# A change to a kernel

A Trainium2 kernel in raw Bass. Each change is traced through the code before it is run; then its result is given, and at the end why.

## The inputs

From the reference program:

~~~python
D_MODEL = 1024
BATCH = 1
SEQ = 512
DEPTH = 2
N_MIXERS = 2
N_HEADS = 16
HEAD_DIM = D_MODEL // N_HEADS
Q_BLOCK = 128
SGU_CHUNK = 128
SGU_WIDTH = 2 * D_MODEL
SGU_GROUPS = 16
SGU_GROUP_DIM = SGU_WIDTH // SGU_GROUPS
FFN_HIDDEN = ((8 * D_MODEL // 3 + 255) // 256) * 256
N_ATTN_LAYERS = (DEPTH + 1) // 2
N_SGU_LAYERS = DEPTH // 2
NORM_EPS = 1e-6
LN_EPS = 1e-5
kernel_name = "fox_gmlp_interleaved_hybrid"
_drawn_inputs = setup_inputs
def setup_inputs(seed: int = 0) -> dict:
    key = jax.random.key(seed)
    ks = jax.random.split(key, 20)
    f32 = jnp.float32
    D = D_MODEL
    def nrm(k, shape, fan_in):
        return jax.random.normal(k, shape, f32) * (fan_in ** -0.5)
    def gain(k, shape):
        return 1.0 + 0.05 * jax.random.normal(k, shape, f32)
    x = jax.random.normal(ks[0], (BATCH, SEQ, D), f32)
    mixer_norm_w = gain(ks[1], (DEPTH, D))
    attn_w_in = nrm(ks[2], (N_ATTN_LAYERS, D, 3 * D + N_HEADS), D)
    attn_b_f = jax.random.uniform(ks[3], (N_ATTN_LAYERS, N_HEADS), f32, 1.0, 6.0)
    attn_w_out = nrm(ks[4], (N_ATTN_LAYERS, D, D), D)
    sgu_w_in = nrm(ks[5], (N_SGU_LAYERS, D, 2 * SGU_WIDTH), D)
    sgu_ln_g = gain(ks[6], (N_SGU_LAYERS, SGU_WIDTH))
    sgu_ln_b = 0.02 * jax.random.normal(ks[7], (N_SGU_LAYERS, SGU_WIDTH), f32)
    sgu_w_s = nrm(ks[8], (N_SGU_LAYERS, SGU_GROUPS, SGU_CHUNK, SGU_CHUNK), SGU_CHUNK)
    sgu_b_s = 1.0 + 0.1 * jax.random.normal(ks[9], (N_SGU_LAYERS, SGU_GROUPS, SGU_CHUNK), f32)
    sgu_w_out = nrm(ks[10], (N_SGU_LAYERS, SGU_WIDTH, D), SGU_WIDTH)
    ffn_norm_w = gain(ks[11], (DEPTH, D))
    ffn_w_in = nrm(ks[12], (DEPTH, D, 2 * FFN_HIDDEN), D)
    ffn_w_out = nrm(ks[13], (DEPTH, FFN_HIDDEN, D), FFN_HIDDEN)
    final_norm_w = gain(ks[14], (D,))
    return {"x": x, "mixer_norm_w": mixer_norm_w, "attn_w_in": attn_w_in,
            "attn_b_f": attn_b_f, "attn_w_out": attn_w_out, "sgu_w_in": sgu_w_in,
            "sgu_ln_g": sgu_ln_g, "sgu_ln_b": sgu_ln_b, "sgu_w_s": sgu_w_s,
            "sgu_b_s": sgu_b_s, "sgu_w_out": sgu_w_out, "ffn_norm_w": ffn_norm_w,
            "ffn_w_in": ffn_w_in, "ffn_w_out": ffn_w_out, "final_norm_w": final_norm_w}
def setup_inputs(seed=0):
    import zlib
    import numpy as np
    out = dict(_drawn_inputs(seed))
    spreads = {}
    factors = {'sgu_ln_g': 3.29, 'sgu_ln_b': 8.0}
    for name, (base, spread) in spreads.items():
        noise = np.random.default_rng([zlib.crc32(name.encode()), seed]).standard_normal(out[name].shape)
        drawn = base * np.exp(spread * noise) if base else spread * noise
        out[name] = __import__('jax').numpy.asarray(drawn.astype(out[name].dtype))
    for name, factor in factors.items():
        out[name] = (out[name] * factor).astype(out[name].dtype)
    return out
~~~

## The kernel

This version passes the check below. Parts that the changes do not touch are left out, as marked.

~~~python
from contextlib import ExitStack
import concourse.bass as bass
from concourse import mybir
F32 = mybir.dt.float32
F32R = mybir.dt.float32r
ALU = mybir.AluOpType
ACT = mybir.ActivationFunctionType
P = 128
T = 512
D = 1024
KD = D // P
TT = T // P
H = 16
HD = D // H
PAIRS = H // 2
STEPS = 2 * TT
G = 16
GW = 2 * D
F = 2816
KF = F // P
KG = GW // P
CW = 256
KC = 8
NORM_EPS = 1e-6
LN_EPS = 1e-5
MASKED = 3.0e38
HALF = (slice(0, HD), slice(HD, P))
PHASES = [("v", 4, 8), ("qk", 8, 16), ("ao", 4, 8), ("in0", 22, 44), ("out0", 12, 8),
          ("sv", 8, 16), ("su", 8, 16), ("so", 8, 8), ("in1", 22, 44), ("out1", 12, 8)]
CHUNK0, TILE0 = {}, {}
# ... lines 31 to 35 left out
CHUNKS = _c
RES0 = {"ao": 0, "out0": 8, "so": 16, "out1": 24}
NORM_ROW = {0: 0, 1: 16, 2: 8, 3: 24}
class Count:
    def __init__(self, sem):
        self.sem, self.n, self.turn = sem, 0, 0
    def inc(self, ins):
        ins.then_inc(self.sem, 1)
        self.n += 1
        return self.now()
    def now(self):
        return self.turn + self.n
class Loop:
    def __init__(self, eng, first, end, own=()):
        self.eng, self.first, self.end, self.own = eng, first, end, own
    def __enter__(self):
        self.fori = self.eng.Fori(self.first, self.end)
        self.i = self.fori.__enter__()
        self.start = [c.n for c, _ in self.own]
        for c, rise in self.own:
            c.turn = (self.i - self.first) * rise
        return self.i
    def __exit__(self, *a):
        out = self.fori.__exit__(*a)
        for (c, rise), n in zip(self.own, self.start):
            assert a[0] is not None or c.n - n == rise, (c.sem, c.n - n, rise)
            c.n, c.turn = n + rise * (self.end - self.first), 0
        return out
def ge(eng, sem, value):
    if not isinstance(value, int) or value > 0:
        eng.wait_ge(sem, value)
def wait_tile(eng, e, first_done, pair, w_used, chunk):
    if e == 0:
        eng.wait_ge(first_done, pair + 1)
    else:
        eng.wait_ge(w_used, chunk + 1)
def trunk_kernel(nc, x, mixer_norm_w, attn_w_in, attn_b_f, attn_w_out, sgu_w_in, sgu_ln_g, sgu_ln_b,
                 sgu_w_s, sgu_b_s, sgu_w_out, ffn_norm_w, ffn_w_in, ffn_w_out, final_norm_w, out):
    ctx = ExitStack()
    with ctx:
        top = [32 + nc.sbuf_base]
        def at(name, shape, dt, offset):
            return nc.alloc_sbuf_tensor_at(name, shape, dt, offset=offset)
        def place(name, shape, dt=F32):
            size = 4
            for s in shape[1:]:
                size *= s
            t = at(name, shape, dt, top[0])
            top[0] += -(-size // 32) * 32
            return t
        def sem(name):
            return ctx.enter_context(nc.semaphore(name))
        top[0] = -(-top[0] // 32) * 32
        xT = place("xT", [P, KD, T])
        xh_at = top[0]
        xh = place("xh", [P, KD, T], F32R)
        xl_at = top[0]
        xl = place("xl", [P, KD, T], F32R)
# ... lines 94 to 96 left out
        tmp = place("tmp", [P, 4, T])
# ... lines 98 to 100 left out
        ident = place("ident", [P, P])
        ones = place("ones", [P, P])
        nw = place("nw", [P, 32])
# ... lines 104 to 111 left out
        V = place("V", [P, TT, D])
# ... lines 113 to 115 left out
        x_tok = at("x_tok", [P, TT, D], F32, o_at)
# ... lines 117 to 126 left out
        S = place("S", [P, 2, T])
        E = place("E", [P, 2, T])
        ET = place("ET", [P, 2, T])
# ... lines 130 to 158 left out
        c_dram = nc.dram_tensor("c_scratch", (H, T), F32).ap()
        bank = [ctx.enter_context(nc.psum_tensor(f"bank{b}", [P, T], F32)) for b in range(8)]
# ... lines 161 to 163 left out
        x_loaded = [sem(f"x_loaded{t}") for t in range(TT)]
# ... lines 165 to 171 left out
        ln_loaded = [sem("ln_loaded0"), sem("ln_loaded1")]
        fw_loaded = sem("fw_loaded")
        stored = sem("stored")
        w_hi = sem("w_hi")
        w_lo = sem("w_lo")
        w_used = sem("w_used")
        wf_hi = sem("wf_hi")
        wf_lo = sem("wf_lo")
        first_done = sem("first_done")
        tile_free = sem("tile_free")
        xsq_done = sem("xsq_done")
        x_turned = sem("x_turned")
        nw_turned = sem("nw_turned")
        nw_ready = sem("nw_ready")
        x_done = sem("x_done")
        xh_done = sem("xh_done")
        xl_done = sem("xl_done")
        sq_done = sem("sq_done")
        sq_added = sem("sq_added")
        summed = sem("summed")
        mean_done = sem("mean_done")
        std_done = sem("std_done")
        r_done = sem("r_done")
        spread = sem("spread")
        rms_done = sem("rms_done")
# ... lines 197 to 243 left out
            "qk": attn_w_in[0].rearrange("(k p) n -> p k n", p=P),
            "ao": attn_w_out[0].rearrange("(k p) n -> p k n", p=P),
            "in0": ffn_w_in[0].rearrange("(k p) n -> p k n", p=P),
            "out0": ffn_w_out[0].rearrange("(k p) n -> p k n", p=P),
            "sv": sgu_w_in[0].rearrange("(k p) n -> p k n", p=P),
            "su": sgu_w_in[0].rearrange("(k p) n -> p k n", p=P),
            "so": sgu_w_out[0].rearrange("(k p) n -> p k n", p=P),
            "in1": ffn_w_in[1].rearrange("(k p) n -> p k n", p=P),
            "out1": ffn_w_out[1].rearrange("(k p) n -> p k n", p=P),
        }
        def apart(eng):
            eng.sem_inc(passed[eng.engine], 1)
        block = ctx.enter_context(nc.Block())
        @block.sync
        def _(sp):
            for t in range(TT):
                sp.dma_start(x_tok[:, t, :], x[0, t * P:(t + 1) * P, :]).then_inc(x_loaded[t], 16)
            def load(slot, n, parts):
                ge(sp, w_lo, n - 1)
                for dst, src in parts:
                    sp.dma_start(dst, src).then_inc(w_loaded[slot], 16)
            def whole(phase, slot, n, col, k0=0, ks=KC):
                h = ks // 2
                load(slot, n, [(raw[:, slot, 0:h, :], w_view[phase][:, k0:k0 + h, bass.ds(col, CW)]),
                               (raw[:, slot, h:ks, :], w_view[phase][:, k0 + h:k0 + ks, bass.ds(col, CW)])])
            for c in range(4):
                whole("v", c % 2, c, 2 * D + c * CW)
                if c == 1:
                    sp.wait_ge(wf_cleared, 1)
                    sp.dma_start(wf[:, :, 0:H], w_view["v"][:, :, 3 * D:3 * D + H]).then_inc(wf_loaded, 16)
                    sp.dma_start(bf[:, :], attn_b_f.rearrange("l (h a) -> (l h) a", a=1)).then_inc(wf_loaded, 16)
            def load_qk(p, slot):
                w = w_view["qk"]
                load(slot, CHUNK0["qk"] + p, [(raw[:, slot, :, 0:P], w[:, :, bass.ds(p * P, P)]),
                                              (raw[:, slot, :, P:CW], w[:, :, bass.ds(p * P + D, P)])])
            def load_c(p, slot):
                ge(sp, s_shifted, STEPS * (p - 1))
                sp.dma_start(c_bc[:, slot, :, :], c_dram[bass.ds(p * 2, 2), :].partition_broadcast(P))\
                    .then_inc(c_loaded[slot], 16)
            load_qk(0, 0)
# ... lines 284 to 293 left out
            def stream(phase, turns, body, first=0):
                with Loop(sp, first, turns) as i:
                    body(i, CHUNK0[phase])
            def columns(phase, col0=0):
                def body(i, n0):
                    for b in range(2):
                        whole(phase, b, i * 2 + (n0 + b), i * (2 * CW) + (col0 + b * CW))
                return body
            def ffn_in(phase):
                def body(i, n0):
                    for b in range(2):
                        whole(phase, b, i * 2 + (n0 + b), i * CW + b * F)
                return body
            def deep(phase, cuts):
                def body(i, n0):
                    n = 0
                    for b in range(2):
                        k0 = 0
                        for ks in cuts:
                            whole(phase, n % 2, i * (2 * len(cuts)) + (n0 + n), i * (2 * CW) + b * CW, k0, ks)
                            k0 += ks
                            n += 1
                return body
# ... lines 317 to 319 left out
            columns("sv", GW)(0, CHUNK0["sv"])
            sp.wait_ge(w_used, CHUNK0["sv"])
            sp.dma_start(ws[:, :, :], sgu_w_s[0].rearrange("g t s -> t g s")).then_inc(ws_loaded, 16)
            stream("sv", 4, columns("sv", GW), 1)
            def load_ln(c, slot):
                ge(sp, gated, 2 * (c - 1))
                for dst, src in ((gbc, sgu_ln_g[0:1, bass.ds(c * CW, CW)]), (bbc, sgu_ln_b[0:1, bass.ds(c * CW, CW)]),
                                 (sbc, sgu_b_s.rearrange("l g t -> l (g t)")[:, bass.ds(c * CW, CW)])):
                    sp.dma_start(dst[:, slot, :], src.partition_broadcast(P)).then_inc(ln_loaded[slot], 16)
# ... lines 329 to 346 left out
        def _(pool):
            step = Count(pool_step)
            nc.gpsimd.memset(ones[:, :], 1.0).then_inc(consts, 1)
            for e, value in enumerate((NORM_EPS, LN_EPS, 1.0)):
                nc.gpsimd.memset(eps[:, e:e + 1], value).then_inc(consts, 1)
            step.inc(nc.gpsimd.memset(ident[:, :], 0.0))
            step.inc(nc.gpsimd.memset(mask32[:, :], 0.0))
            nc.gpsimd.memset(wf[:, :, :], 0.0).then_inc(wf_cleared, 1)
            pool.wait_ge(pool_step, step.now())
            nc.gpsimd.affine_select(out=ident[:, :], in_=ident[:, :], compare_op=ALU.not_equal, fill=1.0, base=0,
                                    pattern=[[-1, P]], channel_multiplier=1).then_inc(consts, 1)
            nc.gpsimd.affine_select(out=mask32[:, :], in_=mask32[:, :], compare_op=ALU.is_ge, fill=MASKED, base=0,
                                    pattern=[[-1, P]], channel_multiplier=1).then_inc(consts, 1)
            def clear_sum(norm):
                ge(pool, summed, norm - 1)
                step.inc(nc.gpsimd.memset(sqsum[:, :], 0.0))
                pool.wait_ge(pool_step, step.now())
            def add_square(r, slot):
                pool.wait_ge(sq_done, r + 1)
                ge(pool, sq_added, r)
                nc.gpsimd.tensor_tensor(sqsum[:, :], sqsum[:, :], sq[:, slot, :], ALU.add).then_inc(sq_added, 1)
            def sum_pass(name, norm):
                clear_sum(norm)
                for b in range(2):
                    add_square(RES0[name] + b, b)
                with Loop(pool, 1, KD // 2) as i:
                    for b in range(2):
                        add_square(i * 2 + (RES0[name] + b), b)
            def ffn(layer):
                with Loop(pool, 0, KF // 2) as i:
                    for b in range(2):
                        pool.wait_ge(silu_done, i * 2 + (layer * KF + b + 1))
                        nc.gpsimd.tensor_tensor(tmp[:, b, :], tmp[:, b, :], rms[:, :], ALU.mult).then_inc(gr_done, 1)
            sum_pass("ao", 1)
            ffn(0)
            sum_pass("out0", 2)
            pool.wait_ge(ws_loaded, 16)
            nc.gpsimd.affine_select(out=ws[:, :, :], in_=ws[:, :, :], compare_op=ALU.is_ge, fill=0.0, base=0,
                                    pattern=[[0, G], [-1, P]], channel_multiplier=1).then_inc(ws_masked, 1)
            def gains(c, slot):
                pool.wait_ge(vc_done, (c + 1) * TT)
                pool.wait_ge(ln_loaded[slot], c * 24 + (48 - 24 * slot))
                for g in range(2):
                    v = vt[:, bass.ds(c * 2 + g, 1), :, :].rearrange("p a t d -> p (a t) d")
                    gain = gbc[:, slot, g * P:(g + 1) * P].unsqueeze(1).broadcast_to([P, TT, P])
                    bias = bbc[:, slot, g * P:(g + 1) * P].unsqueeze(1).broadcast_to([P, TT, P])
                    step.inc(nc.gpsimd.tensor_tensor(v, v, gain, ALU.mult))
                    pool.wait_ge(pool_step, step.now())
                    apart(pool)
                    nc.gpsimd.tensor_tensor(v, v, bias, ALU.add).then_inc(vn_done, 1)
            with Loop(pool, 0, 4, own=[(step, 4)]) as i:
                for b in range(2):
                    gains(i * 2 + b, b)
            sum_pass("so", 3)
            ffn(1)
            clear_sum(4)
            for k in range(KD - 1):
                add_square(k + RES0["out1"], k % 2)
        @block.scalar
        def _(act):
            def upper(slot, n, ks=KC, parts=1):
                for _ in upper_parts(slot, n, ks, parts):
                    pass
            def upper_parts(slot, n, ks=KC, parts=1):
                act.wait_ge(w_loaded[slot], n * 16 + (32 - 16 * slot))
                ge(act, w_used, n - 1)
                for q in range(parts):
                    k0, k1 = ks * q // parts, ks * (q + 1) // parts
                    ins = nc.scalar.activation(wh[:, slot, k0:k1, :], raw[:, slot, k0:k1, :], ACT.Copy)
                    if q == parts - 1:
                        ins.then_inc(w_hi, 1)
                    yield
            def residual(name, k, slot, norm):
                r = k + RES0[name]
                act.wait_ge(tile_free, k + (TILE0[name] + 1))
                if norm < 4:
                    w = nw[:, bass.ds(k + NORM_ROW[norm], 1)]
                    nc.scalar.activation(xh[:, bass.ds(k, 1), :].rearrange("p a t -> p (a t)"),
                                         xT[:, bass.ds(k, 1), :].rearrange("p a t -> p (a t)"),
                                         ACT.Copy, scale=w).then_inc(xh_done, 1)
                ge(act, sq_added, r - 1)
                apart(act)
                nc.scalar.activation(sq[:, slot, :], xT[:, bass.ds(k, 1), :].rearrange("p a t -> p (a t)"),
                                     ACT.Square).then_inc(sq_done, 1)
            def norm_root(norm):
                act.wait_ge(mean_done, norm + 1)
                nc.scalar.activation(cols[:, 0, :], cols[:, 1, :], ACT.Sqrt).then_inc(std_done, 1)
            def norm_rows(n):
                act.wait_ge(spread, n + 1)
                nc.scalar.activation(rms[:, :], ps_s[0][:, :], ACT.Copy).then_inc(rms_done, 1)
            act.dma_start(nw_rows[0:16, :], mixer_norm_w.rearrange("i (k p) -> (i k) p", p=P)).then_inc(nw_loaded, 16)
            act.dma_start(nw_rows[16:32, :], ffn_norm_w.rearrange("i (k p) -> (i k) p", p=P)).then_inc(nw_loaded, 16)
            act.wait_ge(consts, 6)
            for t in range(TT):
                act.wait_ge(x_loaded[t], 16)
                if t > 0:
                    act.wait_ge(xsq_done, t)
                nc.scalar.activation(tmp[:, 0:2, :].rearrange("p a t -> p (a t)"), x_tok[:, t, :], ACT.Square,
                                     accum_out=xsq[:, t:t + 1]).then_inc(xsq_done, 1)
            norm_root(0)
            upper(0, 0)
            act.wait_ge(nw_ready, 1)
            for k in range(KD):
                act.wait_ge(x_turned, k + 1)
                nc.scalar.activation(xh[:, k, :], bank[k][:, :], ACT.Copy, scale=nw[:, k:k + 1]).then_inc(xh_done, 1)
            for k in range(1, KD):
                if k == 2:
                    upper(1, 1)
                act.wait_ge(xl_done, k + 1)
                nc.scalar.activation(xT[:, k, :], bank[k][:, :], ACT.Copy).then_inc(x_done, 1)
            norm_rows(0)
            act.wait_ge(wf_loaded, 32)
            nc.scalar.activation(wfh[:, :, :], wf[:, :, :], ACT.Copy).then_inc(wf_hi, 1)
            nc.scalar.activation(mask[:, :], mask32[:, :], ACT.Copy).then_inc(identr_done, 1)
            nc.scalar.activation(identr[:, :], ident[:, :], ACT.Copy).then_inc(identr_done, 1)
            upper(0, 2)
            upper(1, 3)
            act.wait_ge(fz_done, 1)
            nc.scalar.activation(fa[:, :], fa[:, :], ACT.Exp, scale=-1.0).then_inc(fe_done, 1)
            act.wait_ge(fe_done, 1)
            nc.scalar.activation(fa[:, :], fa[:, :], ACT.Ln, bias=eps[0:H, 2:3]).then_inc(fe_done, 1)
            upper(0, 4)
            upper(1, 5)
            def exps(p, s, b):
                i, n = s % TT, (s % TT + 1) * P
                S0 = p * STEPS + s
                act.wait_ge(s_shifted, S0 + 1)
                ge(act, et_done, S0 - 1)
                nc.scalar.activation(E[:, s % 2, 0:n], S[:, s % 2, 0:n], ACT.Exp, bias=smin[:, s % 2:s % 2 + 1],
                                     scale=-1.0, accum_out=rsum[:, b, s:s + 1]).then_inc(e_done, 1)
            def copy_turned(p, s):
                n = (s % TT + 1) * P
                S0 = p * STEPS + s
                act.wait_ge(et_done, S0 + 1)
                ge(act, pv_done, S0 - 1)
                nc.scalar.activation(ET[:, s % 2, 0:n], ps_t[:, 0:n], ACT.Copy).then_inc(et_ready, 1)
            def out_upper(p):
                act.wait_ge(o_turned, p + 1)
                nc.scalar.activation(oh[:, bass.ds(p, 1), :].rearrange("p a t -> p (a t)"), ps_t[:, :], ACT.Copy)\
                    .then_inc(oh_done, 1)
            def queries_upper(p, b):
                act.wait_ge(tile_free, p * 2 + (TILE0["qk"] + 1))
                for a in range(2):
                    r = HALF[a]
                    ins = nc.scalar.activation(q_both[r, b, a, :], tmp[r, 0, :], ACT.Copy)
                ins.then_inc(qh_done, 1)
            def keys_upper(p, a, b):
                act.wait_ge(tile_free, p * 2 + (TILE0["qk"] + 2))
                for half in HALF:
                    ins = nc.scalar.activation(k_both[half, b, a, :], tmp[HALF[a], 1, :], ACT.Copy)
                ins.then_inc(kh_done, 1)
# ... lines 498 to 527 left out
                def half(i):
                    for n in range(per):
                        if n % len(cuts) == len(cuts) - 1:
                            if name == "ao":
                                upper(n % 2, i * per + (CHUNK0[name] + n + 2))
                            for e in range(2):
                                k = i * 4 + (n // len(cuts) * 2 + e)
                                residual(name, k, e, norm)
                        size = cuts[(n + 2) % len(cuts)] if n + 2 < per else KC
                        if name != "ao":
                            upper(n % 2, i * per + (CHUNK0[name] + n + 2), size)
# ... lines 539 to 544 left out
            def ffn_in(name, layer, norm):
                norm_root(norm)
                norm_rows(norm)
                with Loop(act, 0, KF // 2) as j:
                    for e in range(2):
                        act.wait_ge(tile_free, j * 4 + (TILE0[name] + e + 1))
                        nc.scalar.activation(tmp[:, e, :], tmp[:, e, :], ACT.Silu).then_inc(silu_done, 1)
                    upper(0, j * 2 + (CHUNK0[name] + 2))
                    for e in range(2):
                        act.wait_ge(tile_free, j * 4 + (TILE0[name] + e + 3))
                        nc.scalar.activation(ah[:, bass.ds(j * 2 + e, 1), :].rearrange("p a t -> p (a t)"),
                                             tmp[:, 2 + e, :], ACT.Copy).then_inc(ah_done, 1)
                    upper(1, j * 2 + (CHUNK0[name] + 3))
            residual_pass("ao", 1, (8,))
# ... lines 559 to 561 left out
            with Loop(act, 0, 4) as i:
                for b in range(2):
                    for t in range(TT):
                        act.wait_ge(tile_free, i * 4 + (TILE0["sv"] + 2 * b + t // 2 + 1))
                        v = vt[:, bass.ds(i * 4 + 2 * b, 2), t, :]
                        nc.scalar.activation(v, v, ACT.Gelu).then_inc(vg_done, 1)
# ... lines 568 to 571 left out
            with Loop(act, 0, 4) as i:
                for b in range(2):
                    for e in range(2):
                        act.wait_ge(tile_free, i * 4 + (TILE0["su"] + 2 * b + e + 1))
                        nc.scalar.activation(tmp[:, e, :], tmp[:, e, :], ACT.Gelu).then_inc(u_done, 1)
                    upper(b, i * 2 + (CHUNK0["su"] + b + 2))
                    for e in range(2):
                        act.wait_ge(gated, i * 4 + (2 * b + e + 1))
                        nc.scalar.activation(gh[:, bass.ds(i * 4 + (2 * b + e), 1), :].rearrange("p a t -> p (a t)"),
                                             tmp[:, 2 + e, :], ACT.Copy).then_inc(gh_done, 1)
            residual_pass("so", 3, (8, 8))
            ffn_in("in1", 1, 3)
            for n in range(12):
# ... lines 585 to 592 left out
                if n == 0:
                    act.wait_ge(w_used, CHUNK0["out1"])
                    act.dma_start(fw[:, :], final_norm_w.rearrange("(a d) -> a d", a=1).partition_broadcast(P))\
                        .then_inc(fw_loaded, 16)
# ... lines 597 to 599 left out
            for t in (1, 3):
                nc.scalar.activation(y[:, t, :], y[:, t, :], ACT.Copy, scale=rcol[:, t:t + 1]).then_inc(y_scaled_act, 1)
        @block.vector
        def _(dve):
            step = Count(dve_step)
            def chained(ins):
                dve.wait_ge(dve_step, step.inc(ins))
            def tile_of(buf, k):
                return buf[:, bass.ds(k, 1), :].rearrange("p a t -> p (a t)")
            def lower_parts(slot, n, ks=KC, parts=1):
                dve.wait_ge(w_hi, n + 1)
                ge(dve, w_used, n - 1)
                for q in range(parts):
                    k0, k1 = ks * q // parts, ks * (q + 1) // parts
                    ins = nc.vector.tensor_tensor(wl[:, slot, k0:k1, :], raw[:, slot, k0:k1, :],
                                                  wh[:, slot, k0:k1, :].bitcast(F32), ALU.subtract)
                    if q == parts - 1:
                        ins.then_inc(w_lo, 1)
                    yield
            def lower(slot, n, ks=KC):
                for _ in lower_parts(slot, n, ks):
                    pass
            def input_lower(r, k, norm):
                dve.wait_ge(xh_done, r + (KD + 1))
                nc.vector.scalar_tensor_tensor(out=tile_of(xl, k), in0=tile_of(xT, k),
                                               scalar=nw[:, bass.ds(k + NORM_ROW[norm], 1)],
                                               in1=tile_of(xh, k).bitcast(F32), op0=ALU.mult,
                                               op1=ALU.subtract).then_inc(xl_done, 1)
            def newton(out_, mean, root, r, t):
                chained(nc.vector.reciprocal(r, root))
                chained(nc.vector.tensor_tensor(t, r, r, ALU.mult))
                chained(nc.vector.tensor_tensor(t, t, mean, ALU.mult))
                chained(nc.vector.tensor_scalar(t, t, -0.5, 1.5, ALU.mult, ALU.add))
                return nc.vector.tensor_tensor(out_, r, t, ALU.mult)
            def norm_scale(norm):
                if norm > 0:
                    dve.wait_ge(summed, norm)
                else:
                    dve.wait_ge(xsq_done, TT)
                ins = nc.vector.tensor_scalar(cols[:, 1, :], ps_s[1][:, 0:TT] if norm > 0 else xsq[:, :], 1.0 / D,
                                              NORM_EPS, ALU.mult, ALU.add)
                if norm == 4:
                    chained(ins)
                    dve.wait_ge(summed, 5)
                    ins = nc.vector.scalar_tensor_tensor(out=cols[:, 1, :], in0=ps_s[0][:, 0:TT], scalar=1.0 / D,
                                                         in1=cols[:, 1, :], op0=ALU.mult, op1=ALU.add)
                ins.then_inc(mean_done, 1)
                dve.wait_ge(std_done, norm + 1)
                newton(rcol[:, :], cols[:, 1, :], cols[:, 0, :], cols[:, 2, :], cols[:, 3, :]).then_inc(r_done, 1)
                dve.wait_ge(r_done, norm + 1)
            dve.wait_ge(consts, 6)
            dve.wait_ge(nw_turned, 1)
            nc.vector.tensor_copy(nw[:, :], bank[0][:, 0:32]).then_inc(nw_ready, 1)
            dve.wait_ge(nw_ready, 1)
            norm_scale(0)
            lower(0, 0)
            for k in range(KD):
                dve.wait_ge(xh_done, k + 1)
                if k == 0:
                    nc.vector.tensor_copy(xT[:, k, :], bank[k][:, :])
                nc.vector.scalar_tensor_tensor(out=xl[:, k, :], in0=bank[k][:, :], scalar=nw[:, k:k + 1],
                                               in1=xh[:, k, :].bitcast(F32), op0=ALU.mult,
                                               op1=ALU.subtract).then_inc(xl_done, 1)
            lower(1, 1)
            dve.wait_ge(wf_hi, 1)
            nc.vector.tensor_tensor(wfl[:, :, :], wf[:, :, :], wfh[:, :, :].bitcast(F32), ALU.subtract)\
                .then_inc(wf_lo, 1)
            def values(c, m):
                for t in range(TT):
                    if t % 2 == 0:
                        wait_tile(dve, t // 2, first_done, m // 2, w_used, c)
                    ins = nc.vector.tensor_scalar(V[:, t, c * CW:(c + 1) * CW],
                                                  dense[(m + t // 2) % 4][:, t % 2 * CW:(t % 2 + 1) * CW],
                                                  rcol[:, t:t + 1], None, ALU.mult)
                    if t % 2 == 1:
                        ins.then_inc(tile_free, 1)
            ones_row = ones[0:H, 0:1].broadcast_to([H, T])
            for c in range(4):
                values(c, TILE0["v"] + 2 * c)
                lower(c % 2, c + 2)
                if c == 1:
# ... lines 681 to 684 left out
                    nc.vector.scalar_tensor_tensor(out=fa[:, :], in0=fz[:, :], scalar=-1.0, in1=fz[:, :],
                                                   op0=ALU.mult, op1=ALU.max).then_inc(fz_done, 1)
                if c == 2:
                    dve.wait_ge(fe_done, 2)
# ... lines 689 to 692 left out
            def queries(p, b):
                dve.wait_ge(first_done, p + (TILE0["qk"] // 2 + 1))
                nc.vector.scalar_tensor_tensor(out=tmp[:, 0, :], in0=dense[2 * b][:, :], scalar=-(HD ** -0.5),
                                               in1=rms[:, :], op0=ALU.mult, op1=ALU.mult)\
                    .then_inc(tile_free, 1)
            def keys(p, b):
                dve.wait_ge(w_used, p + (CHUNK0["qk"] + 1))
                nc.vector.tensor_tensor(tmp[:, 1, :], dense[2 * b + 1][:, :], rms[:, :], ALU.mult)\
                    .then_inc(tile_free, 1)
            def queries_lower(p, b):
                dve.wait_ge(qh_done, p + 1)
                for a in range(2):
                    r, other = HALF[a], HALF[1 - a]
                    nc.vector.tensor_tensor(q_both[other, b, a, :], tmp[r, 0, :], q_both[r, b, a, :].bitcast(F32),
                                            ALU.subtract)
            def keys_lower(p, a, b):
                dve.wait_ge(kh_done, p * 2 + (a + 1))
                r = HALF[a]
                nc.vector.tensor_tensor(k_low[r, b, :], tmp[r, 1, :], k_both[r, b, a, :].bitcast(F32),
                                        ALU.subtract).then_inc(kl_done, 1)
            def shift(p, s, b):
                i, n = s % TT, (s % TT + 1) * P
                S0 = p * STEPS + s
                dve.wait_ge(s_done, S0 + 1)
                if s == 0:
                    dve.wait_ge(c_loaded[b], p * 8 + (16 - 8 * b))
                ge(dve, e_done, S0 - 1)
                apart(dve)
                nc.vector.tensor_tensor_reduce(S[:, s % 2, 0:n], ps_s[s % 2][:, 0:n], c_bc[:, b, s // TT, 0:n],
                                               1.0, 3.4e38, ALU.add, ALU.min, smin[:, s % 2:s % 2 + 1])\
                    .then_inc(s_shifted, 1)
            def normalised(p, a, b):
                dve.wait_ge(e_done, p * STEPS + (a + 1) * TT)
                chained(nc.vector.reciprocal(rinv[:, b, :], rsum[:, b, a * TT:(a + 1) * TT]))
                dve.wait_ge(pv_done, p * STEPS + (a + 1) * TT)
                if a == 0:
                    ge(dve, o_turned, p)
                nc.vector.tensor_tensor(o_tok[:, :, a * HD:(a + 1) * HD],
                                        ps_o[:, a * TT * HD:(a + 1) * TT * HD].rearrange("p (i d) -> p i d", d=HD),
                                        rinv[:, b, :].unsqueeze(2).broadcast_to([P, TT, HD]), ALU.mult)\
                    .then_inc(o_ready, 1)
            def out_lower(p):
                dve.wait_ge(oh_done, p + 1)
                nc.vector.tensor_tensor(tile_of(ol, p), ps_t[:, :], tile_of(oh, p).bitcast(F32), ALU.subtract)\
                    .then_inc(ol_done, 1)
# ... lines 738 to 771 left out
            def gained(name, k, e, bank_, pair, chunk):
                wait_tile(dve, e, first_done, pair + TILE0[name] // 2, w_used, chunk + CHUNK0[name])
                nc.vector.tensor_tensor(tile_of(xT, k), tile_of(xT, k), dense[bank_][:, :], ALU.add)\
                    .then_inc(tile_free, 1)
# ... lines 776 to 850 left out
            def centred(c):
                for t in range(TT):
                    v = vt[:, bass.ds(c * 2, 2), t, :]
                    nc.vector.tensor_scalar(v, v, lncol[:, t, 0:1], rstd[:, t:t + 1], ALU.subtract, ALU.mult)\
                        .then_inc(vc_done, 1)
            def gate(c, b, ahead):
                for e in range(2):
                    wait_tile(dve, e, first_done, c + TILE0["su"] // 2, w_used, c + CHUNK0["su"])
                    nc.vector.tensor_tensor(tmp[:, e, :], dense[2 * b + e][:, :], rms[:, :], ALU.mult)\
                        .then_inc(tile_free, 1)
# ... lines 861 to 876 left out
                for e in range(2):
                    dve.wait_ge(gh_done, c * 2 + (e + 1))
                    nc.vector.tensor_tensor(tile_of(gl, c * 2 + e), tmp[:, 2 + e, :],
                                            tile_of(gh, c * 2 + e).bitcast(F32), ALU.subtract).then_inc(gl_done, 1)
            centred(0)
            gate(0, 0, True)
# ... lines 883 to 890 left out
            def result(k):
                dve.wait_ge(y_turned, k + 1)
                nc.vector.tensor_tensor(y[:, :, k * P:(k + 1) * P], bank[4 + k % 4].rearrange("p (t d) -> p t d", d=P),
                                        fw[:, k * P:(k + 1) * P].unsqueeze(1).broadcast_to([P, TT, P]), ALU.mult)\
                    .then_inc(y_copied, 1)
# ... lines 896 to 915 left out
        def _(pe):
            def product(out_, a, b, start, stop):
                nc.tensor.matmul(out_, a[0], b[1], start=start, stop=False)
                nc.tensor.matmul(out_, a[1], b[0], start=False, stop=False)
                return nc.tensor.matmul(out_, a[0], b[0], start=False, stop=stop)
            def w(slot, k, c0, c1):
                return wh[:, slot, k, c0:c1], wl[:, slot, k, c0:c1]
            def by_features(m, b, slot, e, ks, hi, lo, k0=0, first=True, last=True, ready=None):
                if first:
                    ge(pe, tile_free, m - 3)
                for k in range(ks):
                    if ready is not None:
                        pe.wait_ge(ready[0], ready[1] + k0 + k + 1)
                    ins = product(dense[b][:, :], w(slot, k, e * P, (e + 1) * P), (hi[:, k0 + k, :], lo[:, k0 + k, :]),
                                  first and k == 0, last and k == ks - 1)
                if last and e == 0:
                    ins.then_inc(first_done, 1)
                return ins
            def by_tokens(m, b, slot, ready=None, second=None):
                for t in range(TT):
                    if second and t == 2:
                        pe.wait_ge(*second)
                    if t % 2 == 0:
                        ge(pe, tile_free, m + (t // 2 - 3))
                    for k in range(KD):
                        if ready is not None and t == 0:
                            pe.wait_ge(ready[0], ready[1] + k + 1)
                        ins = product(dense[b + t // 2][:, t % 2 * CW:(t % 2 + 1) * CW],
                                      (xh[:, k, t * P:(t + 1) * P], xl[:, k, t * P:(t + 1) * P]), w(slot, k, 0, CW),
                                      k == 0, k == KD - 1)
                    if t == 1:
                        ins.then_inc(first_done, 1)
                return ins
            def chunk_ready(n):
                pe.wait_ge(w_lo, n + 1)
            def norm_sums(norm):
                pe.wait_ge(sq_added, KD * norm)
                for t in range(TT):
                    ins = nc.tensor.matmul(ps_s[1][:, t:t + 1], sqsum[:, t * P:(t + 1) * P], ones[:, 0:1],
                                           start=True, stop=True)
                ins.then_inc(summed, 1)
            def norm_spread(norm):
                pe.wait_ge(r_done, norm + 1)
                for t in range(TT):
                    ins = nc.tensor.matmul(ps_s[0][:, t * P:(t + 1) * P], rcol[:, t:t + 1].broadcast_to([P, P]),
                                           ident[:, :], start=True, stop=True)
                ins.then_inc(spread, 1)
            pe.wait_ge(consts, 6)
            pe.wait_ge(nw_loaded, 32)
            nc.tensor.transpose(bank[0][:, 0:32], nw_rows[:, :], ident[0:32, 0:32]).then_inc(nw_turned, 1)
            pe.wait_ge(nw_ready, 1)
            for t in range(TT):
                pe.wait_ge(x_loaded[t], 16)
                for k in range(KD):
                    ins = nc.tensor.transpose(bank[k][:, t * P:(t + 1) * P], x_tok[:, t, k * P:(k + 1) * P],
                                              ident[:, :])
                    if t == TT - 1:
                        ins.then_inc(x_turned, 1)
            for c in range(4):
                chunk_ready(c)
                by_tokens(TILE0["v"] + 2 * c, 2 * (c % 2), c % 2, (xl_done, 0) if c == 0 else None,
                          (x_done, 1) if c == 0 else None).then_inc(w_used, 1)
                if c == 0:
                    pe.wait_ge(x_done, KD - 1)
                    norm_spread(0)
                if c == 1:
                    pe.wait_ge(wf_lo, 1)
                    for k in range(KD):
                        ins = product(ps_o[:, :], (wfh[:, k, :], wfl[:, k, :]), (xh[:, k, :], xl[:, k, :]),
                                      k == 0, k == KD - 1)
                    ins.then_inc(f_done, 1)
            def qk_part(p, b, part):
                e, q = part // TT, part % TT
                m = p * 2 + (TILE0["qk"] + e)
                if part == 0:
                    chunk_ready(p + CHUNK0["qk"])
                if q == 0:
                    ge(pe, tile_free, m - 3)
                for k in range(2 * q, 2 * q + 2):
                    ins = product(dense[2 * b + e][:, :], w(b, k, e * P, (e + 1) * P), (xh[:, k, :], xl[:, k, :]),
                                  k == 0, k == KD - 1)
                if q == TT - 1:
                    ins.then_inc((first_done, w_used)[e], 1)
            def scores(p, s, b):
                a, i, n = s // TT, s % TT, (s % TT + 1) * P
# ... lines 1001 to 1009 left out
                nc.tensor.matmul(ps_s[s % 2][:, i * P:n], identr[:, :], mask[:, :],
                                 start=False, stop=True, skip_group_check=True).then_inc(s_done, 1)
            def turn(p, s, after_out=False):
                S0 = p * STEPS + s
                pe.wait_ge(e_done, S0 + 1)
                if after_out:
                    pe.wait_ge(ol_done, p)
                ge(pe, et_ready, S0)
                for j in range(s % TT + 1):
                    ins = nc.tensor.transpose(ps_t[:, j * P:(j + 1) * P], E[:, s % 2, j * P:(j + 1) * P], ident[:, :])
                ins.then_inc(et_done, 1)
            def weigh(p, s):
                a, i = s // TT, s % TT
                S0 = p * STEPS + s
                pe.wait_ge(et_ready, S0 + 1)
                ge(pe, o_ready, p * 2 + a)
                for j in range(i + 1):
                    ins = nc.tensor.matmul(ps_o[:, s * HD:(s + 1) * HD], ET[:, s % 2, j * P:(j + 1) * P],
                                           V[:, j, bass.ds(p * P + a * HD, HD)], start=(j == 0), stop=(j == i))
                ins.then_inc(pv_done, 1)
            def turn_out(p, S1):
                pe.wait_ge(o_ready, p * 2 + 2)
                pe.wait_ge(et_ready, S1)
                for t in range(TT):
                    ins = nc.tensor.transpose(ps_t[:, t * P:(t + 1) * P], o_tok[:, t, :], ident[:, :])
                ins.then_inc(o_turned, 1)
# ... lines 1036 to 1054 left out
            def out_part(c, first, end):
                n = CHUNK0["ao"] + c
                for u in range(first, end):
# ... lines 1058 to 1065 left out
                    if k == KD - 1:
                        ins.then_inc((first_done, w_used)[e], 1)
            for part in range(STEPS):
                qk_part(0, 0, part)
# ... lines 1070 to 1084 left out
            out_part(1, 8, 16)
            def residual_pass(name, cuts, hi, lo, ready, i, after_first=None):
                per = 2 * len(cuts)
                n = 0
# ... lines 1089 to 1100 left out
            def ffn_in_chunk(name, j, half, ready=None, between=None):
                chunk_ready(j * 2 + (CHUNK0[name] + half))
                for e in range(2):
                    if e == 1 and between:
                        between()
                    ins = by_features(j * 4 + (TILE0[name] + 2 * half + e), 2 * half + e, half, e, KC, xh, xl,
                                      ready=ready if e == 0 else None)
                ins.then_inc(w_used, 1)
            def ffn_in(name, norm):
                ffn_in_chunk(name, 0, 0, (xl_done, KD * norm), lambda: norm_sums(norm))
                norm_spread(norm)
                ffn_in_chunk(name, 0, 1)
                with Loop(pe, 1, KF // 2) as j:
                    ffn_in_chunk(name, j, 0)
                    ffn_in_chunk(name, j, 1)
# ... lines 1116 to 1119 left out
            def gate_v(c, b, ready=None):
                chunk_ready(c + CHUNK0["sv"])
                by_tokens(c * 2 + TILE0["sv"], 2 * b, b, ready).then_inc(w_used, 1)
# ... lines 1123 to 1138 left out
            def gate_u(c, b):
                chunk_ready(c + CHUNK0["su"])
                for e in range(2):
                    ins = by_features(c * 2 + (TILE0["su"] + e), 2 * b + e, b, e, KC, xh, xl)
                ins.then_inc(w_used, 1)
            def mix(c):
                for e in range(2):
                    pe.wait_ge(vn_done, c * 2 + (e + 1))
                    ge(pe, mix_read, c * 2 + (e - 1))
                    for t in range(TT):
                        ins = nc.tensor.matmul(ps_s[e][:, t * P:(t + 1) * P], vt[:, c * 2 + e, t, :],
                                               wsT[:, c * 2 + e, :], start=True, stop=True)
                    ins.then_inc(mixed, 1)
# ... lines 1152 to 1159 left out
            def turn_back(k):
                pe.wait_ge(tile_free, TILE0["out1"] + k + 1)
                ge(pe, y_copied, k - 3)
                for t in range(TT):
                    ins = nc.tensor.transpose(bank[4 + k % 4][:, t * P:(t + 1) * P], xT[:, k, t * P:(t + 1) * P],
                                              ident[:, :])
                ins.then_inc(y_turned, 1)
# ... lines 1167 to 1191 left out
_INPUTS = ["x", "mixer_norm_w", "attn_w_in", "attn_b_f", "attn_w_out", "sgu_w_in", "sgu_ln_g", "sgu_ln_b",
           "sgu_w_s", "sgu_b_s", "sgu_w_out", "ffn_norm_w", "ffn_w_in", "ffn_w_out", "final_norm_w"]
def kernel(**inputs):
# ... lines 1195 to 1199 left out
    for name in _INPUTS:
        a = np.ascontiguousarray(inputs[name])
        arrays[f"in_{name}"] = a
        args.append(nc.dram_tensor(f"in_{name}", a.shape, mybir.dt.from_np(a.dtype), kind="ExternalInput").ap())
    shape = arrays["in_x"].shape
    args.append(nc.dram_tensor("trunk_out", shape, F32, kind="ExternalOutput").ap())
# ... lines 1206 to 1209 left out
~~~

## The check

Each version is built for the chip and then run in the instruction-level simulator with its race detector on. The run must end, and the outputs must be finite and agree with the reference within bounds. A version can fail by a data race, a semaphore race, a deadlock, NaN or inf, wrong values, a read of memory that it has not written, or a refusal by the build. The simulator fills memory that was never written with NaN and refuses most reads of bytes that still belong to an earlier tile.

## Change 1, to the kernel above

~~~diff
--- before.py
+++ after.py
@@ -181,6 +181,7 @@
         tile_free = sem("tile_free")
         xsq_done = sem("xsq_done")
         x_turned = sem("x_turned")
+        x_weighed = sem("x_weighed")
         nw_turned = sem("nw_turned")
         nw_ready = sem("nw_ready")
         x_done = sem("x_done")
@@ -253,11 +254,18 @@
         }
         def apart(eng):
             eng.sem_inc(passed[eng.engine], 1)
+        def x_half(buf, t, h):
+            return buf[:, 4 * h:4 * h + 4, t * P:(t + 1) * P]
+        def turned(t, h):
+            return bank[4 + 2 * (t % 2) + h].rearrange("p (k t) -> p k t", t=P)
+        def weighed(t, h):
+            return tmp[:, 2 * (t % 2) + h, :].rearrange("p (k t) -> p k t", t=P)
         block = ctx.enter_context(nc.Block())
         @block.sync
         def _(sp):
-            for t in range(TT):
+            def load_x(t):
                 sp.dma_start(x_tok[:, t, :], x[0, t * P:(t + 1) * P, :]).then_inc(x_loaded[t], 16)
+            load_x(0)
             def load(slot, n, parts):
                 ge(sp, w_lo, n - 1)
                 for dst, src in parts:
@@ -268,6 +276,9 @@
                                (raw[:, slot, h:ks, :], w_view[phase][:, k0 + h:k0 + ks, bass.ds(col, CW)])])
             for c in range(4):
                 whole("v", c % 2, c, 2 * D + c * CW)
+                if c == 0:
+                    for t in range(1, TT):
+                        load_x(t)
                 if c == 1:
                     sp.wait_ge(wf_cleared, 1)
                     sp.dma_start(wf[:, :, 0:H], w_view["v"][:, :, 3 * D:3 * D + H]).then_inc(wf_loaded, 16)
@@ -437,29 +448,31 @@
             act.dma_start(nw_rows[0:16, :], mixer_norm_w.rearrange("i (k p) -> (i k) p", p=P)).then_inc(nw_loaded, 16)
             act.dma_start(nw_rows[16:32, :], ffn_norm_w.rearrange("i (k p) -> (i k) p", p=P)).then_inc(nw_loaded, 16)
             act.wait_ge(consts, 6)
+            def input_upper(t):
+                for h in range(2):
+                    act.wait_ge(x_weighed, 2 * t + h + 1)
+                    nc.scalar.activation(x_half(xh, t, h), weighed(t, h), ACT.Copy).then_inc(xh_done, 1)
+            def stream_tile(t):
+                for h in range(2):
+                    nc.scalar.activation(x_half(xT, t, h), turned(t, h), ACT.Copy).then_inc(x_done, 1)
+            input_upper(0)
+            upper(0, 0)
+            stream_tile(0)
+            for t in range(1, TT):
+                input_upper(t)
+                stream_tile(t)
+            upper(1, 1)
             for t in range(TT):
-                act.wait_ge(x_loaded[t], 16)
-                if t > 0:
-                    act.wait_ge(xsq_done, t)
-                nc.scalar.activation(tmp[:, 0:2, :].rearrange("p a t -> p (a t)"), x_tok[:, t, :], ACT.Square,
+                ge(act, xsq_done, t)
+                nc.scalar.activation(E[:, :, :].rearrange("p a t -> p (a t)"), x_tok[:, t, :], ACT.Square,
                                      accum_out=xsq[:, t:t + 1]).then_inc(xsq_done, 1)
             norm_root(0)
-            upper(0, 0)
-            act.wait_ge(nw_ready, 1)
-            for k in range(KD):
-                act.wait_ge(x_turned, k + 1)
-                nc.scalar.activation(xh[:, k, :], bank[k][:, :], ACT.Copy, scale=nw[:, k:k + 1]).then_inc(xh_done, 1)
-            for k in range(1, KD):
-                if k == 2:
-                    upper(1, 1)
-                act.wait_ge(xl_done, k + 1)
-                nc.scalar.activation(xT[:, k, :], bank[k][:, :], ACT.Copy).then_inc(x_done, 1)
-            norm_rows(0)
             act.wait_ge(wf_loaded, 32)
             nc.scalar.activation(wfh[:, :, :], wf[:, :, :], ACT.Copy).then_inc(wf_hi, 1)
             nc.scalar.activation(mask[:, :], mask32[:, :], ACT.Copy).then_inc(identr_done, 1)
             nc.scalar.activation(identr[:, :], ident[:, :], ACT.Copy).then_inc(identr_done, 1)
             upper(0, 2)
+            norm_rows(0)
             upper(1, 3)
             act.wait_ge(fz_done, 1)
             nc.scalar.activation(fa[:, :], fa[:, :], ACT.Exp, scale=-1.0).then_inc(fe_done, 1)
@@ -651,16 +664,21 @@
             dve.wait_ge(nw_turned, 1)
             nc.vector.tensor_copy(nw[:, :], bank[0][:, 0:32]).then_inc(nw_ready, 1)
             dve.wait_ge(nw_ready, 1)
+            for t in range(TT):
+                for h in range(2):
+                    dve.wait_ge(x_turned, 2 * t + h + 1)
+                    ge(dve, xl_done, 2 * t + h - 3)
+                    nc.vector.tensor_tensor(weighed(t, h), turned(t, h),
+                                            nw[:, 4 * h:4 * h + 4].unsqueeze(2).broadcast_to([P, KD // 2, P]),
+                                            ALU.mult).then_inc(x_weighed, 1)
+                for h in range(2):
+                    dve.wait_ge(xh_done, 2 * t + h + 1)
+                    nc.vector.tensor_tensor(x_half(xl, t, h), weighed(t, h), x_half(xh, t, h).bitcast(F32),
+                                            ALU.subtract).then_inc(xl_done, 1)
+                if t == 0:
+                    lower(0, 0)
+            lower(1, 1)
             norm_scale(0)
-            lower(0, 0)
-            for k in range(KD):
-                dve.wait_ge(xh_done, k + 1)
-                if k == 0:
-                    nc.vector.tensor_copy(xT[:, k, :], bank[k][:, :])
-                nc.vector.scalar_tensor_tensor(out=xl[:, k, :], in0=bank[k][:, :], scalar=nw[:, k:k + 1],
-                                               in1=xh[:, k, :].bitcast(F32), op0=ALU.mult,
-                                               op1=ALU.subtract).then_inc(xl_done, 1)
-            lower(1, 1)
             dve.wait_ge(wf_hi, 1)
             nc.vector.tensor_tensor(wfl[:, :, :], wf[:, :, :], wfh[:, :, :].bitcast(F32), ALU.subtract)\
                 .then_inc(wf_lo, 1)
@@ -931,15 +949,17 @@
                 if last and e == 0:
                     ins.then_inc(first_done, 1)
                 return ins
-            def by_tokens(m, b, slot, ready=None, second=None):
+            def by_tokens(m, b, slot, ready=None, inputs=False):
                 for t in range(TT):
-                    if second and t == 2:
-                        pe.wait_ge(*second)
+                    if inputs and t == 1:
+                        turn_input(TT - 1)
                     if t % 2 == 0:
                         ge(pe, tile_free, m + (t // 2 - 3))
                     for k in range(KD):
                         if ready is not None and t == 0:
                             pe.wait_ge(ready[0], ready[1] + k + 1)
+                        if inputs and k % 4 == 0:
+                            pe.wait_ge(xl_done, 2 * t + k // 4 + 1)
                         ins = product(dense[b + t // 2][:, t % 2 * CW:(t % 2 + 1) * CW],
                                       (xh[:, k, t * P:(t + 1) * P], xl[:, k, t * P:(t + 1) * P]), w(slot, k, 0, CW),
                                       k == 0, k == KD - 1)
@@ -964,21 +984,22 @@
             pe.wait_ge(nw_loaded, 32)
             nc.tensor.transpose(bank[0][:, 0:32], nw_rows[:, :], ident[0:32, 0:32]).then_inc(nw_turned, 1)
             pe.wait_ge(nw_ready, 1)
-            for t in range(TT):
+            def turn_input(t):
                 pe.wait_ge(x_loaded[t], 16)
-                for k in range(KD):
-                    ins = nc.tensor.transpose(bank[k][:, t * P:(t + 1) * P], x_tok[:, t, k * P:(k + 1) * P],
-                                              ident[:, :])
-                    if t == TT - 1:
-                        ins.then_inc(x_turned, 1)
+                for h in range(2):
+                    ge(pe, x_done, 2 * t + h - 3)
+                    for k in range(KD // 2):
+                        ins = nc.tensor.transpose(turned(t, h)[:, k, :],
+                                                  x_tok[:, t, (4 * h + k) * P:(4 * h + k + 1) * P], ident[:, :])
+                    ins.then_inc(x_turned, 1)
+            for t in range(TT - 1):
+                turn_input(t)
             for c in range(4):
                 chunk_ready(c)
-                by_tokens(TILE0["v"] + 2 * c, 2 * (c % 2), c % 2, (xl_done, 0) if c == 0 else None,
-                          (x_done, 1) if c == 0 else None).then_inc(w_used, 1)
-                if c == 0:
-                    pe.wait_ge(x_done, KD - 1)
+                by_tokens(TILE0["v"] + 2 * c, 2 * (c % 2), c % 2, inputs=c == 0).then_inc(w_used, 1)
+                if c == 1:
+                    pe.wait_ge(x_done, 2 * TT)
                     norm_spread(0)
-                if c == 1:
                     pe.wait_ge(wf_lo, 1)
                     for k in range(KD):
                         ins = product(ps_o[:, :], (wfh[:, k, :], wfl[:, k, :]), (xh[:, k, :], xl[:, k, :]),
~~~

### Trace

1. The diff, in order.
 - New semaphore `x_weighed`.
 - Helpers: `x_half` (k 4h to 4h+3, token tile t), `turned` (bank 4+2(t%2)+h as [P,4,128]), `weighed` (tmp slot 2(t%2)+h).
 - Sync: x tile 0, weight chunk 0, then x tiles 1 to 3.
 - ACT: `xh` from `weighed`, `xT` from `turned`, squares moved later with output in `E`, `norm_rows(0)` moved after `upper(0, 2)`, and the ACT waits on `x_loaded` and `nw_ready` removed.
 - DVE: writes `weighed` and `xl` per half tile. `norm_scale(0)` comes after `lower(1, 1)`, and the DVE copy of `xT` k=0 is gone.
 - PE: `by_tokens` takes `inputs` and calls `turn_input(3)`. Transposes go to banks 4 to 7, and `norm_spread(0)` moves to c == 1.

2. Shapes. `x_half(xT, t, h)` is [P,4,128]. `turned` splits 512 fp32 into 4 by 128, one whole bank. `weighed` splits one 512-element slot of `tmp` the same way. For t=3, h=1 these are k 4..7, tokens 384..511, bank 7, tmp slot 3. The Square takes 1024 elements of `x_tok` into `E[:, :, :]`, which is 2 by 512. All counts match.

3. Operand rules. The DVE product has one PSUM input (`turned`) and one SBUF input (`nw` broadcast with step 0 over 128), with SBUF fp32 output. The Trainium skill's PSUM page allows at most one PSUM tensor input, so this is legal. Transposes write fp32 into PSUM, each inside one bank. The four transposes sharing a bank do not accumulate, so flags clearing the bank's bits lose nothing.

4. Reuse of banks 4 to 7. Is a bank overwritten while still read? `turn_input` waits `x_done >= 2t+h-3`: t=0,1 skip, t=2 needs 1 and 2, t=3 needs 3 and 4. Bank 4 for t=2 needs increment 1, the ACT read of `turned(0,0)`. The DVE read of that bank precedes it: `input_upper(0)` waits `x_weighed` 1 and 2 before `stream_tile(0)`. For t=3, bank 6 needs increment 3, from `turned(1,0)`. ACT and DVE never share a bank at once, since both `x_weighed` increments of a tile come before its `stream_tile`. Closed.

5. Reuse of tmp. `weighed(2,0)` overwrites slot 0 after `xl_done >= 1`. That increment is the DVE subtract that read slot 0, and it waited `xh_done` 1, the ACT read. `weighed(3,1)` needs `xl_done >= 4`, the subtract of (1,1) on slot 3. The subtract reads DVE's own product: its `xh_done` wait covers an ACT instruction that waited `x_weighed`, so the read-after-write has a semaphore chain.

6. PE reads of xh and xl. With `inputs`, at k=0 and k=4 PE waits `xl_done >= 2t+1` and `2t+2`. t=0: 1, 2; t=1: 3, 4; t=3: 7, 8. DVE increments t major, h minor, the same numbering. Each `xl` half follows the `xh` half through `xh_done`. Chunks c=1..3 come after value 8.

7. Deadlock at the start. PE issues transposes for t=0, 1 freely, then t=2 needs `x_done` 1. ACT reaches it after `input_upper(0)` and `upper(0, 0)`, which needs 32 on `w_loaded[0]`. The sync queue issues chunk 0 right after x tile 0, with no wait (`n - 1` is -1). DVE t=0 needs `x_turned` 1, 2 and `xh_done` 1, 2, then `lower(0, 0)` needs `w_hi` 1 from ACT, which needs nothing from DVE beyond `x_weighed` 2. PE `chunk_ready(0)` then gets `w_lo` 1.

8. `turn_input(3)` inside `by_tokens`. It needs `x_done` 3, 4 from `stream_tile(1)`, which of PE's work depends only on transposes already issued. DVE t=3 waits for `x_turned` 7, 8, issued before PE waits `xl_done` 3, and ACT t=3 waits for DVE's `x_weighed` 7, 8. No cycle. Bank 0 at that moment holds the finished group of t=0. The t=1 group starts afterwards in disjoint columns, and the inserted transposes target banks 6 and 7, so no open sum is disturbed.

9. Norm chain. ACT runs `upper(1, 1)` (`w_loaded[1] >= 32`, no `w_used` wait), then squares 0..3 and `norm_root(0)` on `mean_done` 1. DVE passes `lower(1, 1)` at `w_hi` 2, then waits `xsq_done` 4. ACT copies wf and gives `wf_hi`, and `upper(0, 2)` needs `w_used` 1 and `w_loaded[0]` 64. Chunk 2 loads after `w_lo` 1, fine. `norm_rows(0)` needs `spread` 1, which PE issues after its c=1 product: `w_lo` 2, `x_done` 8, `r_done` 1, all available. `upper(1, 3)` follows. DVE c=0 needs `w_hi` 3 and c=1 needs `w_hi` 4. PE's `wf_lo` wait is met before `values(0)`. PE c=2 needs `tile_free` 1, 2 and `w_lo` 3, from DVE c=0. No cycle.

10. `rms` is now written after `wf_hi`. Does the DVE work at c == 1 read it too early? The lines before `fz_done` are left out. What prints is that `lower(c % 2, c + 2)` precedes them and waits `w_hi` 4, raised by `upper(1, 3)`, behind `norm_rows(0)` on ACT. The skill gives ACT as a strict FIFO, so the value is present by then.

11. `ps_s[0]` and `ps_o`. The alias lines are left out; presumably they are banks 4 to 7. PE waits `x_done` 8 before the spread and before the forget product. Eight `x_done` increments imply all DVE and ACT reads of `turned` are finished, whichever bank each name is. The next PE use of `ps_s[0]` comes after later `chunk_ready` waits, and `w_lo` 4 covers the rms copy.

12. Removed waits. ACT reading `x_tok[:, t, :]` no longer waits `x_loaded[t]`. Chain: PE waited `x_loaded[t]`, transposed, `x_turned`, DVE, `x_weighed` 2t+2, ACT in `input_upper(t)`. All four have happened before the first square. ACT's opening `nw` read is gone, and its later `nw` reads in `residual` come after its `x_weighed` waits, which DVE raises behind its `nw` copy. DVE still waits `nw_ready` before using `nw`, and PE waits it before leaving bank 0.

13. `E` as scratch and the longer life of `x_tok`. Squares order themselves with `xsq_done >= t`. DVE waits 4, raises `mean_done`, and ACT waits that, so later `E` writes by `exps` are ordered. Later ACT writes and later DVE writes after `norm_scale(0)` to the `o_at` bytes also follow the squares. Whether a buffer in left-out lines shares `E` (such as `wf`, filled by a DMA about then) cannot be seen.

14. Totals for later waits. `xh_done` 8, `xl_done` 8, `x_turned` 8, `spread` 1, `mean_done` 1, as before: `input_lower` waiting `r + KD + 1` and `ready` at `KD * norm` still hold. Only `x_done` grows from 7 to 8, and its printed waits were rewritten. `xT` is fully written: 4 tiles by 2 halves.

15. Weighing. Values are the same product x times weight split into high and low, and the sum of squares is unchanged. The riskiest access is the Square output into `E`, closed for printed users by the `xsq_done`, `mean_done` chain; next is bank reuse, closed by `ge(pe, x_done, 2 * t + h - 3)`. No fault appears in the printed lines, so a pass is expected, with the hidden aliases as the remaining doubt.

Verdict before the run: it passes the check (chance of passing: 85 in 100).

### Result

The version passed the check.

## Why change 1 passed

A near version deadlocked:

~~~text
DeadlockException: Deadlock detected!
simulate(): machine quiescent with 52 timeline(s) still parked — deadlock:
  core 0 I-128: parked on SemWait { wait: SyncWait { sync_type: semaphore, id: 118, ant_name: Some("w_lo"), wait_mode: sem_ge_imm, wait_value: Some(3), wait_reg: None }, receive_overhead_ns: 0 }
  core 0 I-2148: parked on SemWait { wait: SyncWait { sync_type: semaphore, id: 120, ant_name: Some("wf_hi"), wait_mode: sem_ge_imm, wait_value: Some(1), wait_reg: None }, receive_overhead_ns: 7 }
[cut]
~~~

From that version to this one:

~~~diff
--- before.py
+++ after.py
@@ -679,8 +679,8 @@
                     lower(0, 0)
             lower(1, 1)
+            norm_scale(0)
             dve.wait_ge(wf_hi, 1)
             nc.vector.tensor_tensor(wfl[:, :, :], wf[:, :, :], wfh[:, :, :].bitcast(F32), ALU.subtract)\
                 .then_inc(wf_lo, 1)
-            norm_scale(0)
             def values(c, m):
                 for t in range(TT):
~~~

The tightest place is the two-way exchange between ACT and DVE after `lower(1, 1)`. ACT does four squares, then `norm_root(0)`, which waits `mean_done` 1, and only then copies `wf` and raises `wf_hi`. DVE raises `mean_done` inside `norm_scale(0)`. In this version `norm_scale(0)` stands before `dve.wait_ge(wf_hi, 1)`, so each side gives before it takes: `xsq_done` 4, `mean_done` 1, `std_done` 1, then `wf_hi` 1.

The near version put `norm_scale(0)` after that wait. DVE then held at `wf_hi` 1 while ACT held at `mean_done` 1, each increment queued behind the other's wait. The message shows the DVE half: I-2148 parked on `wf_hi` with value 1, a wait printed only on DVE. I-128, on `w_lo` value 3, is likely the sync queue at `load_qk(0, 0)`, where `ge(sp, w_lo, n - 1)` has n = 4. PE would be held earlier, at `r_done` 1 in `norm_spread(0)`. The ACT entry is not in the printed part.

The deciding rule comes from the code: a wait holds everything later in its engine's stream, so the producer of `mean_done` may not follow a wait that needs its consumer. Bank and `tmp` reuse hold by `ge(pe, x_done, 2 * t + h - 3)` and `ge(dve, xl_done, 2 * t + h - 3)`.

On a chip. No chip run of this version is shown, and a pass in the simulator leaves that open.

The trace in hindsight. The forecast was right. Step 9 decided it: it ran `xsq_done` 4, `mean_done` 1 and then the `wf` copy in the order the engines meet them, though it did not point out that `norm_scale(0)` preceding the `wf_hi` wait is what prevents a cycle. Step 15 named the Square output into `E` as the riskiest access; the near run shows this norm chain breaks with one moved line. Steps 10, 11 and 13 leaned on left-out lines: the `c == 1` code on DVE, the bank names `ps_s` and `ps_o`, and buffers that may share bytes with `E`. The pass settles these for the simulator's check only.

To carry over. When a block is moved between two engines that exchange values in both directions, list each engine's waits and increments in order and check that no increment the other side needs sits behind a wait on that side's later increment.
